# A change to a kernel

A Trainium2 kernel in Tile. Each change is traced through the code before it is run; then its result is given, and at the end why.

## The inputs

From the reference program:

~~~python
D_MODEL = 1024
BATCH = 1
SEQ = 512
DEPTH = 2
HEAD_DIM = 64
N_HEADS = D_MODEL // HEAD_DIM
MIX_WIDTH = N_HEADS * HEAD_DIM
NSA_HEADS = N_HEADS // 2
NSA_KV = 2
NSA_GROUP = NSA_HEADS // NSA_KV
FOX_HEADS = N_HEADS // 4
SB_HEADS = N_HEADS - NSA_HEADS - FOX_HEADS
ROPE_DIM = HEAD_DIM // 4
ROPE_THETA = 500000.0
CMP_LEN = 32
CMP_STRIDE = 16
CMP_HIDDEN = 2 * HEAD_DIM
SEL_LEN = 64
SEL_TOPN = 16
WINDOW = 512
FORCE_SCORE = 1.0e4
Q_BLOCK = 128
SEL_Q_BLOCK = 64
N_GROUPS = 4
EXPERTS_PER_GROUP = 8
N_EXPERTS = N_GROUPS * EXPERTS_PER_GROUP
EXPERT_TOPK = 2
D_EXPERT = D_MODEL // 2
MOE_CHUNK = 256
EPS = 1e-6
NEG = -1e30
KV_W = NSA_KV * HEAD_DIM
IN_SIZES = (NSA_HEADS * HEAD_DIM, KV_W, KV_W, KV_W, KV_W, KV_W, KV_W, NSA_HEADS * 3,
            FOX_HEADS * HEAD_DIM, FOX_HEADS * HEAD_DIM, FOX_HEADS * HEAD_DIM, FOX_HEADS,
            SB_HEADS * HEAD_DIM, SB_HEADS * HEAD_DIM, SB_HEADS * HEAD_DIM)
D_IN = sum(IN_SIZES)
_drawn_inputs = setup_inputs
def setup_inputs(seed: int = 0) -> dict:
    key = jax.random.key(seed)
    ks = jax.random.split(key, 24)
    L, D = DEPTH, D_MODEL
    def nrm(k, shape, s):
        return s * jax.random.normal(k, shape, jnp.float32)
    return {
        'x': nrm(ks[0], (BATCH, SEQ, D), 1.0),
        'c': nrm(ks[1], (BATCH, D), 1.0),
        'norm1_g': 1.0 + nrm(ks[2], (L, D), 0.02),
        'norm2_g': 1.0 + nrm(ks[3], (L, D), 0.02),
        'ada_w': nrm(ks[4], (L, D, 6 * D), 0.5 * D ** -0.5),
        'ada_b': nrm(ks[5], (L, 6 * D), 0.02),
        'w_in': nrm(ks[6], (L, D, D_IN), D ** -0.5),
        'b_forget': 2.0 + nrm(ks[7], (L, FOX_HEADS), 0.1),
        'cmp_pos_k': nrm(ks[8], (L, CMP_LEN, HEAD_DIM), 0.1),
        'cmp_w1_k': nrm(ks[9], (L, CMP_LEN * HEAD_DIM, CMP_HIDDEN), (CMP_LEN * HEAD_DIM) ** -0.5),
        'cmp_w2_k': nrm(ks[10], (L, CMP_HIDDEN, HEAD_DIM), CMP_HIDDEN ** -0.5),
        'cmp_pos_v': nrm(ks[11], (L, CMP_LEN, HEAD_DIM), 0.1),
        'cmp_w1_v': nrm(ks[12], (L, CMP_LEN * HEAD_DIM, CMP_HIDDEN), (CMP_LEN * HEAD_DIM) ** -0.5),
        'cmp_w2_v': nrm(ks[13], (L, CMP_HIDDEN, HEAD_DIM), CMP_HIDDEN ** -0.5),
        'out_norm_g': 1.0 + nrm(ks[14], (L, MIX_WIDTH), 0.02),
        'w_out': nrm(ks[15], (L, MIX_WIDTH, D), MIX_WIDTH ** -0.5),
        'router_group_w': nrm(ks[16], (L, D, N_GROUPS), D ** -0.5),
        'router_group_b': nrm(ks[17], (L, N_GROUPS), 0.01),
        'router_expert_w': nrm(ks[18], (L, D, N_EXPERTS), D ** -0.5),
        'router_expert_b': nrm(ks[19], (L, N_EXPERTS), 0.01),
        'expert_w1': nrm(ks[20], (L, N_EXPERTS, D, D_EXPERT), D ** -0.5),
        'expert_w3': nrm(ks[21], (L, N_EXPERTS, D, D_EXPERT), D ** -0.5),
        'expert_w2': nrm(ks[22], (L, N_EXPERTS, D_EXPERT, D), D_EXPERT ** -0.5),
        'final_g': 1.0 + nrm(ks[23], (D,), 0.02),
    }
def setup_inputs(seed=0):
    import zlib
    import numpy as np
    out = dict(_drawn_inputs(seed))
    spreads = {}
    factors = {'norm1_g': 4.274,
     'norm2_g': 3.572,
     'b_forget': 5.503,
     'cmp_pos_k': 8.0,
     'out_norm_g': 4.489,
     'router_group_b': 8.0,
     'router_expert_b': 7.085,
     'final_g': 2.903}
    for name, (base, spread) in spreads.items():
        noise = np.random.default_rng([zlib.crc32(name.encode()), seed]).standard_normal(out[name].shape)
        drawn = base * np.exp(spread * noise) if base else spread * noise
        out[name] = __import__('jax').numpy.asarray(drawn.astype(out[name].dtype))
    for name, factor in factors.items():
        out[name] = (out[name] * factor).astype(out[name].dtype)
    return out
~~~

## The kernel

This version passes the check below. Parts that the changes do not touch are left out, as marked.

~~~python
import math
from contextlib import ExitStack
import numpy as np
import concourse.bass as bass
import concourse.tile as tile
from concourse import mybir
from concourse.bass import ds
F32 = mybir.dt.float32
F32R = mybir.dt.float32r
BF = mybir.dt.bfloat16
I32 = mybir.dt.int32
AF = mybir.ActivationFunctionType
OP = mybir.AluOpType
AX = mybir.AxisListType.X
PSUM = bass.MemoryType.PSUM
D, S, L = 1024, 512, 2
NE, DE = 32, 512
EPS = 1e-6
NEG = -1e30
NK = D // 128
NT = S // 128
THETA = 500000.0
LOG_EXP = "natural_log_exp_and_others"
C_ID, C_SEL, C_PM, C_VALID, C_COS, C_SIN, C_CCOS, C_CSIN, C_TRI, C_IOTA, C_I16 = (
    0, 128, 129, 130, 131, 643, 1155, 1219, 1283, 1411, 1476)
C_ONE = C_TRI + 127
CF_W = 1492
B_ID, B_CAU, B_STR, B_CMP, B_LT, B_BLK, B_FOX, B_E32 = 0, 128, 256, 384, 512, 640, 768, 1280
CB_W = 1344
S_N1, S_N2, S_ON, S_RB, S_BF, S_PE, S_WR, S_W2K, S_W2V, S_ADA = (
    0, 8, 16, 24, 60, 64, 96, 384, 512, 576)
SM_W = 608
MOD = {"sh1": 0, "sc1": 1, "g1": 2, "sh2": 3, "sc2": 4, "g2": 5}
def constants():
# ... lines 35 to 39 left out
    def tables(pos):
        ang = pos.astype(np.float32)[None, :] * inv[d % 8].astype(np.float32)[:, None]
        c, s = np.cos(ang), np.sin(ang)
        c[d >= 16] = 1.0
        s[d < 8] *= -1
        s[d >= 16] = 0.0
        return c, s
    cf[:, C_COS:C_COS + 512], cf[:, C_SIN:C_SIN + 512] = tables(np.arange(512))
    end = np.tile(np.arange(32) * 16 + 31, 2)
    cf[:, C_CCOS:C_CCOS + 64], cf[:, C_CSIN:C_CSIN + 64] = tables(end)
    cf[:, C_TRI:C_TRI + 128] = p[:, None] <= p[None, :]
    cf[:, C_IOTA:C_IOTA + 65] = np.arange(65)
    cf[:, C_PM] = p % 64 + 1
    cf[::32, C_SEL] = 1.0
    cf[:, C_VALID] = p >= 31
    cf[:, C_I16:C_I16 + 16] = np.arange(16)
    cb = np.zeros((128, CB_W), np.float32)
    k = np.arange(128)
    cb[:, B_ID:B_ID + 128] = np.eye(128)
    cb[:, B_CAU:B_CAU + 128] = np.where(k[None, :] > p[:, None], NEG, 0.0)
    cb[:, B_STR:B_STR + 128] = np.where(k[None, :] >= p[:, None], NEG, 0.0)
    n = np.arange(32)
    for i in range(4):
        bad = (16 * n[None, :] + 31 > 128 * i + p[:, None]) | (n[None, :] == 31)
        cb[:, B_CMP + 32 * i:B_CMP + 32 * i + 32] = np.where(bad, NEG, 0.0)
    cb[:, B_LT:B_LT + 128] = p[:, None] < k[None, :]
    cb[:, B_BLK:B_BLK + 128] = ((p[:, None] // 64) == (k[None, :] // 64)) / 64.0
    for h in range(4):
        cb[h, B_FOX + 128 * h:B_FOX + 128 * h + 128] = 1.0
        cb[32 + h, B_FOX + 128 * h:B_FOX + 128 * h + 128] = 1.0
    e = np.arange(32)
    cb[e, B_E32 + e] = 1.0
    cb[e, B_E32 + 32 + (e ^ 1)] = 1.0
    return cf, cb
RING, RING2 = 3, 5
BUFS = {"L": 18, "W": 8, "P": 4, "o": 6, "us": 4}
SLOTS = {"ring": RING, "ring2": RING2}
ROT = [i ^ 8 if i < 16 else i for i in range(32)]
ADA = (0, 50)
UNITS = ("sb", "nsa", "fox")
class K:
    def __init__(self, ctx, tc, a, taps=None, layers=(0, 1), moe=True):
        self.ctx, self.tc, self.nc, self.a = ctx, tc, tc.nc, a
        self.taps = taps or {}
        self.layers, self.moe_on = layers, moe
        self.P = ctx.enter_context(tc.tile_pool(name="persist", bufs=1))
        self.free = {"ring": RING}
        self.pools = {"ring": ctx.enter_context(tc.tile_pool(name="ring", bufs=RING))}
        self.tiles, self.todo = {}, []
        self.pend = None
        self.flip = 0
        self.plan()
        self.run()
    def steps(self, l):
        first = l == self.layers[0]
        ada = [("ada", l, nm, c) for nm in ("g1", "sh2", "sc2", "g2") for c in range(2)]
        if first and len(self.layers) > 1:
            ada += [("ada", 1, nm, c) for nm in ("sh1", "sc1") for c in range(2)]
        st = [("ada", l, nm, c) for c in range(2) for nm in ("sc1", "sh1")] if first else []
        st += [("ln",), ("v", 2), ("qk", 6), ("qk", 7)]
        rest = self.order()
        at = [round(ADA[0] + (ADA[1] - ADA[0]) * i / len(ada)) for i in range(len(ada))]
        for i, x in enumerate(rest):
            st.append(x)
            while at and at[0] <= i:
                st.append(ada.pop(0))
                at.pop(0)
        return st + ada
    def order(self):
        nsa = lambda pr: [("nsa",)] * 8
        return ([("sb",)] * 9 + [("v", 0), ("qk", 2), ("qk", 3), ("qk", 0), ("cmp",), ("qk", 1), ("wo", (6, 7))]
                + nsa(0) + [("qk", 4)] + nsa(1) + [("qk", 5)] + nsa(2) + [("v", 1)] + nsa(3) + [("nsa",)]
                + [("fox",)] * 9 + [("wo", (0, 1)), ("router",), ("wo", (2, 3, 4)), ("wo", (5,))])
    def plan(self):
        a, t = self.a, self.todo
        for l in self.layers:
            for s in self.steps(l):
                if s[0] == "ada":
                    _, m, nm, c = s
                    col = MOD[nm] * 1024 + c * 512
                    for h in range(2):
                        src = a["ada_w"][m].rearrange("(k p) n -> p k n", p=128)[:, 4 * h:4 * h + 4, col:col + 512]
                        t.append((("ada", m, nm, c, h), src, [128, 4, 512]))
                elif s[0] == "qk":
                    t.append((("wqk", l, s[1]), a["wqk"][l, s[1]], [128, NK, 256]))
# ... lines 125 to 128 left out
                elif s[0] == "cmp":
                    for kv in "kv":
                        src = a["cmp_w1_" + kv][l].rearrange("(m p) n -> p m n", p=128)
                        t.append((("cmp", l, kv), src, [128, 16, 128]))
                elif s[0] == "wo":
                    for k in s[1]:
                        t.append((("wo", l, k), a["w_out"][l, 128 * k:128 * k + 128, :], [128, D]))
            if self.moe_on:
                for e in range(NE):
                    for h in range(2):
                        for w in ("w1", "w3"):
                            src = a["expert_" + w][l, e].rearrange("(k p) n -> p k n", p=128)[:, 4 * h:4 * h + 4, :]
                            t.append(((w, l, e, h), src, [128, 4, 512]))
                    for h in range(2):
                        src = a["expert_w2"][l, e].rearrange("(k p) n -> p k n", p=128)[:, 2 * h:2 * h + 2, :]
                        t.append((("w2", l, e, h), src, [128, 2, 1024]))
        self.next = 0
    def pump(self):
        while self.next < len(self.todo):
            key, src, shape = self.todo[self.next]
            own = key[0] in ("w1", "w2", "w3") and key[1] == self.layer
            pool = next((p for p, n in self.free.items() if n and (p == "ring" or own)), None)
            if pool is None:
                return
            self.next += 1
            self.free[pool] -= 1
            x = self.pools[pool].tile(shape, F32, name="ring_" + "_".join(map(str, key)), tag=pool, bufs=SLOTS[pool])
            self.nc.sync.dma_start(out=x, in_=src)
            self.tiles[key] = x, pool
    def get(self, *key):
        if key not in self.tiles:
            self.pump()
        return self.tiles[key][0]
    def done(self, *key):
        self.free[self.tiles.pop(key)[1]] += 1
        self.pump()
    def tap(self, name, ap):
        if name in self.taps:
            self.nc.sync.dma_start(out=self.taps[name], in_=ap)
    def ev(self, out, in_):
        self.flip ^= 1
        if self.flip:
            self.nc.scalar.copy(out, in_)
        else:
            self.nc.vector.tensor_copy(out, in_)
    def split(self, hi, lo, x, he=None, le=None):
        (he or self.nc.scalar.copy)(hi, x)
        (le or self.nc.vector).tensor_sub(lo, x, hi)
    def t4(self, tag, shape, dt, name):
        return (self.P if tag == "L" else self.M).tile(shape, dt, name=name, tag=tag, bufs=BUFS[tag])
    def bank(self, name="bank"):
        if self.nb == 8:
            tag = "up" if name == "up" else "b"
        else:
            tag = "T" if name in ("T", "Sc", "hn", "lg", "cmp_p", "cmp_q", "cmp_r") else "pj"
        return self.ps.tile([128, 512], F32, name=name, tag=tag, bufs={"b": 6, "up": 2, "T": 2, "pj": 2}[tag])
    def banks2(self, name):
        return self.ps.tile([128, 2, 512], F32, name=name, tag="S", bufs=2)
    def run(self):
# ... lines 188 to 190 left out
        self.cT = P.tile([128, NK], F32, name="cT")
        nc.gpsimd.dma_start(out=self.cT, in_=a["c"])
        self.x = P.tile([128, NT, D], F32, name="x")
        self.cf = P.tile([128, CF_W], F32, name="cf")
# ... lines 195 to 199 left out
        for l in self.layers:
            self.layer = l
            with ExitStack() as c:
                self.M = c.enter_context(self.tc.tile_pool(name=f"mix{l}", bufs=1, reuse_waits="tile"))
                self.ps = c.enter_context(self.tc.tile_pool(name=f"mps{l}", bufs=1, space=PSUM, reuse_waits="tile"))
                self.nb = 4
                self.mixer()
            if self.moe_on:
                with ExitStack() as c:
                    self.M = c.enter_context(self.tc.tile_pool(name=f"moe{l}", bufs=1, reuse_waits="tile"))
                    self.ps = c.enter_context(self.tc.tile_pool(name=f"eps{l}", bufs=1, space=PSUM, reuse_waits="tile"))
                    self.nb = 8
                    self.pools["ring2"], self.free["ring2"] = self.M, RING2
                    self.moe()
                    del self.pools["ring2"], self.free["ring2"]
        self.final()
    def consts(self):
        nc, P, a = self.nc, self.P, self.a
        self.ones_bf = P.tile([128, 128], BF, name="ones_bf")
        nc.vector.memset(self.ones_bf, 1.0)
        self.ident = self.cf[:, C_ID:C_ID + 128]
        self.eps = P.tile([128, 1], F32, name="eps")
        nc.vector.memset(self.eps, EPS)
        e = P.tile([128, NK], F32, name="silu_e")
        nc.scalar.activation(e, self.cT, AF.Exp, scale=-1.0)
        nc.vector.tensor_scalar_add(e, e, 1.0)
        nc.vector.reciprocal(e, e)
        nc.vector.tensor_mul(self.cT, self.cT, e)
    def late(self):
        nc, P, a = self.nc, self.P, self.a
        load = lambda out, in_: self.tc.keep_in_program_order(nc.gpsimd.dma_start(out=out, in_=in_))
        self.cbf = P.tile([128, B_BLK], BF, name="cbf")
        self.cr = P.tile([128, CB_W - B_BLK], F32R, name="cr")
        for o, out in ((0, self.cbf), (B_BLK, self.cr)):
            w = out.shape[1]
            cb = self.t4("L", [128, w], F32, "cb")
            load(cb, a["cb"][:, o:o + w])
            nc.vector.tensor_copy(out, cb)
# ... lines 238 to 240 left out
    def smalls(self, l, load=None):
        nc = self.nc
        load = load or nc.gpsimd.dma_start
        if l not in self.sm:
            self.sm[l] = self.P.tile([128, SM_W], F32, name=f"sm{l}")
            load(out=self.sm[l], in_=self.a["sm"][l])
            self.gr[l] = self.P.tile([128, 512], F32, name=f"gr{l}")
            for i in range(4):
                load(out=self.gr[l][32 * i:32 * i + 1, :], in_=self.a["adag"][l, i:i + 1, :])
            self.mods[l] = self.P.tile([128, 32], F32, name=f"mods{l}")
    def ada(self, l, nm, c):
        nc = self.nc
        self.ada_flush()
        s = self.M.tile([128, 512], F32, name="ada_s")
        one = self.cf[:, C_SEL:C_SEL + 1]
        if l == self.layers[0] and nm in ("sh1", "sc1"):
            p = self.bank("ada_p")
            for h in range(2):
                w = self.get("ada", l, nm, c, h)
                for j in range(4):
                    nc.tensor.matmul(p[32 * j:32 * j + 32, :], self.cT[:, 4 * h + j:4 * h + j + 1].to_broadcast([128, 32]),
                                     w[:, j, :], start=h == 0, stop=h == 1, skip_group_check=True,
                                     tile_position=(0, 32 * j))
                self.done("ada", l, nm, c, h)
            nc.scalar.copy(s, p)
# ... lines 266 to 280 left out
    def ada_flush(self):
        if self.pend:
            self.ada_sum(*self.pend)
            self.pend = None
    def ada_sum(self, l, nm, c, s, one):
        nc = self.nc
        q = self.bank("ada_q")
        if nm in ("g1", "g2"):
            i = 32 * ({"g1": 0, "g2": 2}[nm] + c)
            nc.tensor.matmul(q, one.to_broadcast([128, 128]), s, start=True, stop=True)
            r = self.gr[l][i:i + 1, :]
            nc.vector.tensor_add(r, r, q[i:i + 1, :])
            return
        i = {"sh1": 0, "sc1": 1, "sh2": 2, "sc2": 3}[nm]
        for j in range(4):
            nc.tensor.matmul(q[:, j:j + 1], s[:, 128 * j:128 * j + 128], one,
                             start=j == 0, stop=j == 3, skip_group_check=True)
        o = 8 * i + 4 * c
        m = self.mods[l][:, o:o + 4]
# ... lines 300 to 303 left out
    def gate_rows(self, l, g, out):
        for c in range(2):
            i = 32 * ({"g1": 0, "g2": 2}[g] + c)
            p = self.bank("gb_p")
            self.nc.tensor.matmul(p, self.cf[i:i + 1, C_SEL:C_SEL + 1].to_broadcast([1, 128]), self.gr[l][i:i + 1, :], start=True, stop=True,
                                  tile_position=(i, 0))
            if g == "g1":
                self.ev(out[:, 512 * c:512 * c + 512], p)
            else:
                for b in range(2):
                    self.ev(out[64 * b:64 * b + 64, b ^ c, :], p[64 * b:64 * b + 64, :])
    def rstd(self, t, junk, table=False):
        nc = self.nc
        ss = self.M.tile([128, 2], F32, name="ss", bufs=4)
        nc.scalar.activation(junk, self.x[:, t, :], AF.Square, accum_out=ss[:, 0:1])
        if table:
            self.tc.keep_in_program_order(nc.scalar.preload_act_table_set(LOG_EXP))
        nc.scalar.activation(ss[:, 1:2], ss[:, 0:1], AF.Ln, scale=1.0 / D, bias=self.eps)
        nc.scalar.activation(ss[:, 1:2], ss[:, 1:2], AF.Exp, scale=-0.5)
        return ss[:, 1:2]
    def add_to_x(self, p, t, c):
        x = self.x[:, t, 512 * c:512 * c + 512]
        self.nc.vector.tensor_add(x, x, p)
# ... lines 327 to 348 left out
    def ln1(self, l):
# ... lines 350 to 352 left out
        n1 = {}
        self.h = [self.t4("L", [128, 2, 512], F32R, f"h{k}") for k in range(NK)]
        def norm(pr):
            for t in (2 * pr, 2 * pr + 1):
                n1[t] = self.t4("P", [128, D], F32, "nrm")
                nc.vector.tensor_scalar_mul(n1[t], self.x[:, t, :], self.rstd(t, n1[t], t == 0))
        def turn(pr, kh):
# ... lines 360 to 365 left out
            for k in range(4):
                kk = 4 * kh + k
                f = self.us((128, 256))
                nc.vector.tensor_scalar(f, p[:, k, :], mods[:, 8 + kk:9 + kk], mods[:, kk:kk + 1], op0=OP.mult, op1=OP.add)
                h = self.h[kk]
                self.split(h[:, 0, r], h[:, 1, r], f, le=nc.gpsimd if k % 2 else nc.vector)
        for i in range(2):
# ... lines 373 to 378 left out
    def us(self, shape=(128, 512), dt=F32):
        return self.M.tile(list(shape), dt, name="us", bufs=BUFS["us"])
    def proj_qk(self, l, c):
        nc, M = self.nc, self.M
        w = self.get("wqk", l, c)
        kind = ("q", "q", "z", "k", "q", "k", "q", "k")[c]
        if kind == "z":
            self.Z = self.t4("L", [128, 4, 32, 8], F32, "Z")
        pre = self.banks2("pj2") if c >= 6 else None
        for s in range(2):
            parts = []
            for h in range(2):
                wh = self.t4("W", [128, 4, 128], F32R, "wh")
                wl = self.t4("W", [128, 4, 128], F32R, "wl")
                self.split(wh, wl, w[:, 4 * h:4 * h + 4, 128 * s:128 * s + 128], le=nc.gpsimd)
                parts.append((wh, wl))
# ... lines 395 to 400 left out
            if kind == "z":
                nc.scalar.copy(u.rearrange("p (q t) -> p q t", q=2), p.rearrange("p (t q) -> p q t", q=2))
                for g in range(2):
                    z = self.Z[:, 2 * s + g].rearrange("p n m -> p (n m)")
                    for q in range(2):
                        nc.sync.dma_start(out=z[64 * q:64 * q + 64], in_=u[64 * g:64 * g + 64, 256 * q:256 * q + 256])
                continue
            nc.scalar.activation(u, p, AF.Identity, scale=0.125 if kind == "q" else 1.0)
            if c < 4:
# ... lines 410 to 413 left out
                nc.vector.tensor_add(u, u, r)
            hl = self.t4("L", [128, 2, 512], F32R, f"{kind}{c}{s}")
            self.split(hl[:, 0, :], hl[:, 1, :], u)
            if kind == "q":
# ... lines 418 to 421 left out
    def proj_v(self, l, g):
        nc, M = self.nc, self.M
        W = 284 if g == 0 else 256
        if g == 0:
            v = M.tile([128, NT, W], F32, name="v0")
        else:
            v = self.t4("L", [128, NT, W], F32, f"v{g}")
        parts = []
        for h in range(2 if g == 0 else 1):
            w = self.get("wv", l, g, h)
            for j in range(0, w.shape[1], 2):
                wh = self.t4("W", [128, 2, W], F32R, "vh")
                wl = self.t4("W", [128, 2, W], F32R, "vl")
                self.split(wh, wl, w[:, j:j + 2, :], le=nc.gpsimd)
                parts.append((wh, wl))
# ... lines 437 to 452 left out
        if g == 0:
            self.gp1 = M.tile([128, NT, 24], F32, name="gp1")
# ... lines 455 to 458 left out
    def forget(self, l):
        nc, M = self.nc, self.M
        f = M.tile([128, NT, 4], F32, name="fx")
        nc.vector.tensor_add(f, self.V[0][:, :, 280:284], self.sm[l][:, None, S_BF:S_BF + 4].to_broadcast([128, NT, 4]))
        e = M.tile([128, NT, 4], F32, name="fe")
# ... lines 464 to 469 left out
        for t in range(NT):
            if t < NT - 1:
                n = 512 - 128 * (t + 1)
                nc.tensor.matmul(p[0:4, 128 * (t + 1):512], f[:, t, :], self.cf[:, C_ONE:C_ONE + 1].to_broadcast([128, n]),
                                 start=t == 0, stop=False, skip_group_check=True)
            nc.tensor.matmul(p[0:4, 128 * t:128 * t + 128], f[:, t, :], self.cf[:, C_TRI:C_TRI + 128],
                             start=False, stop=True, skip_group_check=True)
        self.fr = M.tile([128, 512], F32R, name="fr")
        nc.vector.memset(self.fr.bitcast(F32), 0.0)
# ... lines 479 to 481 left out
    def compress(self, l):
        nc, M, sm = self.nc, self.M, self.sm[l]
        X = [self.t4("L", [128, 4, 8, 32], F32, f"X{h}") for h in range(2)]
# ... lines 485 to 493 left out
        for m in range(8):
            for h in range(2):
                for c in range(4):
                    nc.tensor.matmul(p[32 * c:32 * c + 32, 0:128], X[h][:, c, m, :], w[c // 2][:, 8 * h + m, :],
                                     start=m == 0 and h == 0, stop=m == 7 and h == 1, skip_group_check=True,
                                     tile_position=(0, 32 * c))
        for kv in "kv":
            self.done("cmp", l, kv)
        e = M.tile([128, 128], F32, name="cmp_e", tag="cp", bufs=2)
# ... lines 503 to 508 left out
        h = M.tile([128, 128], F32, name="cmp_h", tag="cp", bufs=2)
# ... lines 510 to 513 left out
        r = self.bank("cmp_r")
        nc.tensor.matmul(r[:, 0:64], sm[:, S_W2K:S_W2K + 128], h[:, 0:64], start=True, stop=True)
        for g in range(2):
            nc.tensor.matmul(r[:, 64 + 64 * g:128 + 64 * g],
                             h4[:, g].rearrange("p a n -> p (a n)"),
                             sm[:, S_W2V:S_W2V + 64], start=False, stop=True, skip_group_check=True)
        u = M.tile([128, 64], F32, name="cmp_u")
        nc.scalar.copy(u, r[:, 0:64])
        self.cv = M.tile([128, 2, 64], F32, name="cv")
        nc.vector.tensor_copy(self.cv, r[:, 64:192].rearrange("p (g d) -> p g d", g=2))
        rot = M.tile([128, 64], F32, name="cmp_rot")
# ... lines 525 to 528 left out
        self.ck = M.tile([128, 2, 64], F32R, name="ck")
# ... lines 530 to 549 left out
    def transposed(self, p, i):
        pt = self.bank("T")
        n = 128 * (i + 1)
        for kt in range(i + 1):
            self.nc.tensor.transpose(pt[:, 128 * kt:128 * kt + 128], p[:, 128 * kt:128 * kt + 128], self.ident)
        o = self.M.tile([128, 512], F32, name="PT", bufs=4)
        self.ev(o[:, :n], pt[:, :n])
        return o
    def softmax(self, s, i, gate=None):
        nc, M = self.nc, self.M
        n = 128 * (i + 1)
        m = M.tile([128, 4], F32, name="sm_m", bufs=4)
        nc.vector.tensor_reduce(m[:, 0:2], s[:, :, :n], AX, OP.max, negate=True)
        p = self.t4("P", [128, 2, 512], F32, "Pm")
        for j in range(2):
            nc.scalar.activation(p[:, j, :n], s[:, j, :n], AF.Exp, bias=m[:, j:j + 1], accum_out=m[:, 2 + j:3 + j])
# ... lines 566 to 571 left out
    def units(self, us, score, out):
        pend = None
        for u in us:
            s = self.banks2("S")
            p = score(s, *u)
            if pend is not None:
                out(*pend)
            pend = (s, p) + u
            yield
        out(*pend)
    def weighted(self, s, p, i, v):
        pts = [self.transposed(p[:, b, :], i) for b in range(2)]
        for kt in range(i + 1):
            for b in range(2):
                self.nc.tensor.matmul(s[64 * b:64 * b + 64, 0, 0:128], v(kt, b), pts[b][:, 128 * kt:128 * kt + 128],
                                      start=kt == 0, stop=kt == i, skip_group_check=True, tile_position=(0, 64 * b))
        return s[:, 0, 0:128]
    def nsa(self, l):
        nc, M = self.nc, self.M
        cmp, o = {}, {}
        def score(s, pr, i, j):
            if pr % 2 == 0 and j == 0:
                cmp[i] = self.nsa_cmp(pr, i)
            self.scores(s, i, self.Q[pr // 2, pr % 2], self.Kt[3, j], B_CAU)
            g = 6 * pr + 1 + j
            return self.softmax(s, i, self.gp1[:, i, g:g + 4:3])
        def out(s, p, pr, i, j):
# ... lines 599 to 601 left out
            O = self.weighted(s, p, i, lambda kt, b: self.V[0][:, kt, 128 * j + 64 * b:128 * j + 64 * b + 64])
            if j == 0:
                for b in range(2):
                    h = 32 * (2 * (pr % 2) + b)
                    nc.tensor.matmul(O[64 * b:64 * b + 64, :], self.cv[h:h + 32, b, :], cmp[i][h:h + 32, :],
                                     start=False, stop=True, skip_group_check=True, tile_position=(h, 64 * b))
                nc.scalar.copy(c, O)
            else:
# ... lines 610 to 613 left out
    def nsa_cmp(self, pr, i):
        nc, M = self.nc, self.M
        s = self.bank("Sc")
        for b in range(2):
            q = self.Q[pr // 2, b]
            for j, (x, y) in enumerate(((0, 0), (0, 1), (1, 0))):
                nc.tensor.matmul(s[:, 64 * b:64 * b + 64], q[:, x, 128 * i:128 * i + 128], self.ck[:, y, :],
                                 start=b == 0 and j == 0, stop=False, skip_group_check=True)
        nc.tensor.matmul(s[:, :128], self.cbf[:, B_ID:B_ID + 128],
                         self.cbf[:, None, B_CMP + 32 * i:B_CMP + 32 * i + 32].to_broadcast([128, 4, 32]),
                         start=False, stop=True, skip_group_check=True)
        s3 = s[:, :128].rearrange("p (h n) -> p h n", h=4)
        m = M.tile([128, 8], F32, name="cm", bufs=2)
        nc.vector.tensor_reduce(m[:, 0:4], s3, AX, OP.max)
        p = M.tile([128, 4, 32], F32, name="cp", bufs=2)
# ... lines 629 to 638 left out
        o = M.tile([128, 128], F32, name="cpt", bufs=5)
        nc.vector.tensor_copy(o, t[:, :128])
        return o
    def pair_out(self, c):
        o = {}
        def out(s, p, pr, i):
            if i == 0:
                o[0] = self.o32()
            v = self.V[1 if c == 4 else 2]
            O = self.weighted(s, p, i, lambda kt, b: v[:, kt, 128 * pr + 64 * b:128 * pr + 64 * b + 64])
            self.nc.scalar.copy(o[0][:, 128 * i:128 * i + 128], O)
            if i == NT - 1:
                self.head_norm(o[0], c + pr)
        return out
    def fox(self, l):
        def score(s, pr, i):
            self.scores(s, i, self.Q[4, pr], self.Kt[5, pr], B_CAU, fox=2 * pr)
            return self.softmax(s, i)
        return self.units([(pr, i) for pr in range(2) for i in range(NT)], score, self.pair_out(4))
    def sb(self, l):
        nc = self.nc
        ones = self.cf[:, C_ONE:C_ONE + 1]
        def score(s, pr, i):
            n = 128 * (i + 1)
            self.scores(s, i, self.Q[6, pr], self.Kt[7, pr], B_STR)
            p = self.t4("P", [128, 2, 512], F32, "Pm")
            c = self.t4("P", [128, 2, 512], F32, "sbc")
            nc.scalar.activation(p[:, :, :n], s[:, :, :n], AF.Abs)
            nc.scalar.activation(p[:, :, :n], p[:, :, :n], AF.Exp, scale=-1.0)
# ... lines 668 to 676 left out
    def o32(self):
        return self.t4("o", [128, 512], F32, "o32")
    def head_norm(self, o, pr):
        nc, M = self.nc, self.M
        sq = M.tile([128, 512], F32, name="PT", bufs=4)
        nc.scalar.activation(sq, o, AF.Square)
        hl = self.t4("P", [128, 2, 512], F32R, "hilo")
        self.split(hl[:, 0, :], hl[:, 1, :], sq)
        p = self.bank("hn")
# ... lines 686 to 693 left out
    def out_proj(self, l, ks):
        nc = self.nc
        last = ks == (5,)
        if ks[0] == 6:
            self.gb = self.t4("L", [128, D], F32, "gb1")
            self.gate_rows(l, "g1", self.gb)
        oh, parts = {}, {}
        for k in ks:
            w = self.get("wo", l, k)
            nc.gpsimd.tensor_mul(w, w, self.gb)
            oh[k] = self.t4("L", [128, 2, 512], F32R, f"oh{k}")
            self.split(oh[k][:, 0, :], oh[k][:, 1, :], self.O[k])
        for c in range(2):
            for k in ks:
                parts[k, c] = self.t4("W", [128, 512], F32R, "woh"), self.t4("W", [128, 512], F32R, "wol")
                self.split(*parts[k, c], self.tiles["wo", l, k][0][:, 512 * c:512 * c + 512], le=nc.gpsimd)
            if not last:
# ... lines 711 to 723 left out
    def out_tile(self, t, c, oh, parts):
        nc = self.nc
        p = self.bank("po")
        for n, k in enumerate(oh):
            for i, (x, y) in enumerate(((0, 0), (1, 0), (0, 1))):
                nc.tensor.matmul(p, oh[k][:, x, 128 * t:128 * t + 128], parts[k, c][y], start=n == 0 and i == 0,
                                 stop=n == len(oh) - 1 and i == 2)
        self.add_to_x(p, t, c)
    def router(self, l):
        nc, sm, mods = self.nc, self.sm[l], self.mods[l]
        p = self.bank("rb")
        for k in range(NK):
            nc.tensor.matmul(p[:, :36], mods[:, 16 + k:17 + k].to_broadcast([128, 128]),
                             sm[:, S_WR + 36 * k:S_WR + 36 * k + 36], start=k == 0, stop=k == NK - 1)
        b = sm[:, S_RB:S_RB + 36]
        nc.vector.tensor_add(b, b, p[:, :36])
        w = sm[:, S_WR:S_WR + 288].rearrange("p (k c) -> p k c", k=NK)
        nc.vector.tensor_mul(w, w, mods[:, 24:32, None].to_broadcast([128, NK, 36]))
    def moe(self):
        l = self.layer
        self.route(l, self.lo)
        self.experts(l, self.nh, self.nl)
    def moe_in(self, t):
        nc, M, sm = self.nc, self.M, self.sm[self.layer]
        if t == 0:
            self.nh, self.nl = [], []
            self.lo = self.P.tile([128, NT, 36], F32, name="lo")
        x = self.x[:, t, :]
        nh, nl = self.t4("L", [128, D], F32R, f"nh{t}"), self.t4("L", [128, D], F32R, f"nl{t}")
        xt = self.t4("L", [128, NK, 128], F32, "xT")
        r = self.rstd(t, nh)
        p = self.banks2("xT_p")
        for h in range(2):
# ... lines 757 to 763 left out
        nc.vector.scalar_tensor_tensor(self.lo[:, t, :], p[:, :36], r, sm[:, S_RB:S_RB + 36], op0=OP.mult, op1=OP.add)
        nc.scalar.activation(nh, x, AF.Copy, scale=r)
        nc.vector.scalar_tensor_tensor(nl, x, r, nh, op0=OP.mult, op1=OP.subtract)
        self.nh.append(nh)
        self.nl.append(nl)
    def first(self, oh, d, n):
        nc = self.nc
        nc.vector.scalar_tensor_tensor(oh, d, 0.0, self.desc[:, None, :n].to_broadcast([128, NT, n]),
                                       op0=OP.is_equal, op1=OP.mult)
        c = self.M.tile([128, NT, 1], F32, name="fm", bufs=2)
        nc.vector.tensor_reduce(c, oh, AX, OP.max)
        nc.vector.tensor_tensor(oh, oh, c.to_broadcast([128, NT, n]), op=OP.is_equal)
    def less_max(self, out, x, n, m):
        self.nc.vector.tensor_reduce(m, x, AX, OP.max)
        self.nc.vector.tensor_sub(out, x, m.to_broadcast([128, NT, n]))
    def route(self, l, lo):
        nc, M, cf = self.nc, self.M, self.cf
        sc = lambda name, *shape: M.tile([128] + list(shape), F32, name=name)
# ... lines 782 to 799 left out
        sel = M.tile([128, NT, 32], BF, name="selb")
        nc.vector.tensor_add(sel, oh[0], oh[1])
        p = self.bank("rank")
        for t in range(NT):
            for u in range(t + 1):
                lhs = self.cbf[:, B_LT:B_LT + 128] if u == t else self.ones_bf
                nc.tensor.matmul(p[:, 32 * t:32 * t + 32], lhs, sel[:, u, :], start=t == 0, stop=u == t,
                                 skip_group_check=True)
        for u in range(NT):
            nc.tensor.matmul(p[:, 128:160], self.ones_bf, sel[:, u, :], start=False, stop=u == NT - 1,
                             skip_group_check=True)
        self.rank = sc("rankm", NT, 32)
        nc.vector.scalar_tensor_tensor(self.rank, p[:, :128].rearrange("p (t e) -> p t e", t=NT), 1.0, sel,
# ... lines 813 to 828 left out
    def places(self):
        nc, M = self.nc, self.M
        q = self.bank("rankT")
        for t in range(NT):
            nc.tensor.transpose(q[0:32, 128 * t:128 * t + 128], self.rank[:, t, :], self.ident)
        self.rankT = M.tile([32, 512], F32R, name="rankT")
        nc.vector.tensor_copy(self.rankT, q[0:32, :])
    def chunks(self):
        nc, M, cf, cnt = self.nc, self.M, self.cf, self.cnt
        sc = lambda name, *shape: M.tile([128] + list(shape), F32, name=name)
        thr = sc("thr", 7)
        nc.vector.tensor_scalar_mul(thr, cf[:, C_IOTA + 1:C_IOTA + 8], 64.0)
        gt = M.tile([128, 32, 7], F32, name="gt", tag="us", bufs=BUFS["us"])
        nc.vector.tensor_tensor(gt, cnt[:, :, None].to_broadcast([128, 32, 7]), thr[:, None, :].to_broadcast([128, 32, 7]),
                                op=OP.is_gt)
        ex = sc("ex", 32)
        nc.vector.tensor_reduce(ex, gt, AX, OP.add)
        end = sc("end", 32)
        one = sc("one", 32)
        nc.vector.memset(one, 1.0)
        nc.vector.tensor_tensor_scan(end, one, ex, 0.0, OP.mult, OP.add)
        le = M.tile([128, 16, 32], F32, name="le", tag="us", bufs=BUFS["us"])
        i16 = cf[:, C_I16:C_I16 + 16]
        nc.vector.tensor_tensor(le, end[:, None, :].to_broadcast([128, 16, 32]), i16[:, :, None].to_broadcast([128, 16, 32]),
                                op=OP.is_le)
        ce, cs = sc("ce", 16), sc("cs", 16)
        nc.vector.tensor_reduce(ce, le, AX, OP.add)
        nc.vector.tensor_mul(le, le, ex[:, None, :].to_broadcast([128, 16, 32]))
        nc.vector.tensor_reduce(cs, le, AX, OP.add)
        nc.vector.tensor_sub(cs, i16, cs)
        self.cbase = sc("cbase", 16)
        nc.vector.tensor_scalar(self.cbase, cs, 64.0, 65.0, op0=OP.mult, op1=OP.add)
        nc.vector.tensor_scalar_min(ce, ce, 31.0)
        self.ci = M.tile([128, 17], I32, name="ci")
        nc.vector.tensor_copy(self.ci[:, 0:16], ce)
        nc.vector.tensor_copy(self.ci[:, 16:17], end[:, 31:32])
    def experts(self, l, nh, nl):
        nc, M = self.nc, self.M
        mods = self.mods[l][:, 16:32]
        G, XE, SC, U, F, H, Y = {}, {}, {}, {}, {}, {}, {}
        def onehot(q):
            G[q] = self.t4("L", [128, NT, 4, 64], F32R, "G")
            for t in range(NT):
                nc.vector.tensor_tensor(G[q][:, t], self.rank[:, t, 4 * q:4 * q + 4, None].to_broadcast([128, 4, 64]),
                                        self.cf[:, None, C_IOTA + 1:C_IOTA + 65].to_broadcast([128, 4, 64]), op=OP.is_equal)
        def weights(q):
            p = self.bank("wc")
            for j in range(4):
                for t in range(NT):
                    nc.tensor.matmul(p[64:128, j:j + 1], G[q][:, t, j, :].bitcast(F32),
                                     self.wt[:, t, 4 * q + j:4 * q + j + 1], start=j == 0 and t == 0, stop=t == NT - 1,
                                     skip_group_check=True, tile_position=(0, 64))
            SC[q] = M.tile([128, 4], F32, name="wsc", bufs=2)
            nc.vector.memset(SC[q][0:64, :], 1.0)
            nc.vector.tensor_copy(SC[q][64:128, :], p[64:128, 0:4])
        def gather(q, i):
            if i == 0:
                XE[q] = [self.t4("L", [128, 4, 256], F32, "xeT") for _ in range(2)]
            p = self.bank("xg")
            for k in (2 * i, 2 * i + 1):
                r = p[:, 256 * (k % 2):256 * (k % 2) + 256]
                for t in range(NT):
                    for j, x in enumerate((nh, nl)):
                        nc.tensor.matmul(r, x[t][:, 128 * k:128 * k + 128], G[q][:, t].rearrange("p e s -> p (e s)"),
                                         start=t == 0 and j == 0, stop=t == NT - 1 and j == 1, skip_group_check=True)
                nc.scalar.activation(XE[q][k // 4][:, k % 4, :], r, AF.Identity, scale=mods[:, 8 + k:9 + k], bias=mods[:, k:k + 1])
        def up(e, hs=(0, 1)):
# ... lines 896 to 899 left out
            for h in hs:
                w = [self.get(x, l, e, h) for x in ("w1", "w3")]
                for kk in range(4):
                    k = 4 * h + kk
                    for b in range(2):
                        nc.tensor.matmul(p[64 * b:64 * b + 64, :], XE[q][k // 4][:, k % 4, 64 * j:64 * j + 64], w[b][:, kk, :],
                                         start=k == 0, stop=k == 7, skip_group_check=True, tile_position=(0, 64 * b))
                for x in ("w1", "w3"):
                    self.done(x, l, e, h)
            if 1 in hs:
                F[e] = M.tile([128, 512], F32, name="F", bufs=2)
                nc.scalar.activation(F[e], p, AF.Copy, scale=SC[q][:, j:j + 1])
        def act(e):
            p = self.bank("fT")
            for f in range(4):
                nc.tensor.transpose(p[:, 128 * f:128 * f + 128], F[e][:, 128 * f:128 * f + 128], self.ident)
            p3 = p.rearrange("p (f s) -> p f s", f=4)
            s = M.tile([128, 4, 64], F32, name="sil", bufs=2)
            nc.scalar.activation(s, p3[:, :, 0:64], AF.Silu)
            H[e] = M.tile([128, 4, 64], F32, name="hT", bufs=2)
            nc.vector.tensor_mul(H[e], s, p3[:, :, 64:128])
        def down(e):
            p = self.bank("down")
            pr, o = divmod(e, 2)
            if o == 0:
                Y[pr] = [self.t4("L", [128, 2, 512], F32R, nm) for nm in ("Yh", "Yl")]
            for h in range(2):
                w = self.get("w2", l, e, h)
                for ff in range(2):
                    f = 2 * h + ff
                    for b in range(2):
                        c = b ^ o
                        nc.tensor.matmul(p[64 * b:64 * b + 64, :], H[e][:, f, :], w[:, ff, 512 * c:512 * c + 512],
                                         start=f == 0, stop=f == 3, skip_group_check=True, tile_position=(0, 64 * b))
                self.done("w2", l, e, h)
            y = M.tile([128, 512], F32, name="us", bufs=BUFS["us"])
            nc.vector.tensor_mul(y, p, self.gb[:, o, :])
            for b in range(2):
                r, c = slice(64 * b, 64 * b + 64), b ^ o
                self.split(Y[pr][0][r, c, :], Y[pr][1][r, c, :], y[r, :])
        def scatter(pr):
            e = 2 * pr
            st = []
            for c in range(2):
                p = self.bank("sb")
                o = B_E32 - B_BLK + 32 * c + e
                w = M.tile([32, 2, 64], F32R, name="rsel", bufs=2)
                nc.vector.tensor_copy(w, self.cr[0:32, o:o + 2, None].to_broadcast([32, 2, 64]))
                nc.tensor.matmul(p, w.rearrange("p a b -> p (a b)"), self.rankT, start=True, stop=True)
                s = M.tile([128, 512], F32R, name="S", bufs=4)
                nc.vector.tensor_scalar(s, p, self.cf[:, C_PM:C_PM + 1], None, op0=OP.is_equal)
                st.append(s)
            for t in range(NT):
                for c in range(2):
                    p = self.bank("sc")
                    for j in range(2):
                        nc.tensor.matmul(p, st[c][:, 128 * t:128 * t + 128], Y[pr][j][:, c, :], start=j == 0, stop=j == 1)
                    self.add_to_x(p, t, c)
        onehot(0)
        for h in range(2):
            gather(0, 2 * h)
            gather(0, 2 * h + 1)
            if h:
                weights(0)
            up(0, (h,))
        for e in range(NE):
            q, j = divmod(e, 4)
            if e:
                up(e)
            if j == 0 and q < 7:
                onehot(q + 1)
            if e:
                down(e - 1)
            act(e)
            if q < 7:
                if j == 0:
                    weights(q + 1)
                gather(q + 1, j)
            if e == 0:
                self.places()
                self.gb = M.tile([128, 2, 512], F32, name="gb2")
                self.gate_rows(l, "g2", self.gb)
            if e == 3:
                self.chunks()
            if e >= 2 and e % 2 == 0:
                scatter(e // 2 - 1)
        down(NE - 1)
        scatter(NE // 2 - 1)
        self.overflow(l, nh, nl)
        self.tap("x2", self.x)
    def overflow(self, l, nh, nl):
        nc, M, a = self.nc, self.M, self.a
        mods = self.mods[l][:, 16:32]
        n = nc.values_load(self.ci[0:1, 16:17], min_val=0, max_val=15)
        with self.tc.For_i(0, n, 1) as i:
            e = nc.values_load(self.ci[0:1, ds(i, 1)], engines=[mybir.EngineType.SP, mybir.EngineType.DVE],
                               min_val=0, max_val=31)
            r = M.tile([128, NT, 2], F32, name="ov_r")
            nc.vector.tensor_scalar(r[:, :, 0:1], self.rank[:, :, ds(e, 1)], self.cbase[:, ds(i, 1)], None, op0=OP.subtract)
            nc.vector.tensor_copy(r[:, :, 1:2], self.wt[:, :, ds(e, 1)])
            G = self.t4("L", [128, NT, 2, 64], F32R, "ov_G")
            for t in range(NT):
                nc.vector.tensor_tensor(G[:, t], r[:, t, 0:1, None].to_broadcast([128, 2, 64]),
                                        self.cf[:, None, C_IOTA:C_IOTA + 64].to_broadcast([128, 2, 64]), op=OP.is_equal)
            p = self.bank("wc")
            for t in range(NT):
                nc.tensor.matmul(p[64:128, 0:1], G[:, t, 0, :].bitcast(F32), r[:, t, 1:2], start=t == 0, stop=t == NT - 1,
                                 tile_position=(0, 64))
            sc = M.tile([128, 4], F32, name="wsc", bufs=2)
            nc.vector.memset(sc[0:64, 0:1], 1.0)
            nc.vector.tensor_copy(sc[64:128, 0:1], p[64:128, 0:1])
            xe = M.tile([128, NK, 64], F32, name="ov_x", tag="F", bufs=2)
            for k in range(NK):
                p = self.bank("xg")
                for t in range(NT):
                    for j, x in enumerate((nh, nl)):
                        nc.tensor.matmul(p[:, 0:64], x[t][:, 128 * k:128 * k + 128], G[:, t, 0, :],
                                         start=t == 0 and j == 0, stop=t == NT - 1 and j == 1)
                nc.scalar.activation(xe[:, k, :], p[:, 0:64], AF.Identity, scale=mods[:, 8 + k:9 + k], bias=mods[:, k:k + 1])
            p = self.bank("up")
            for h in range(2):
                for b, x in enumerate(("expert_w1", "expert_w3")):
                    w = M.tile([128, 4, 512], F32, name="ov_w", tag="ring2", bufs=RING2)
                    src = a[x][l][ds(e, 1)].rearrange("o (k p) n -> p (o k) n", p=128)
                    nc.sync.dma_start(out=w, in_=src[:, 4 * h:4 * h + 4, :])
                    for kk in range(4):
                        k = 4 * h + kk
                        nc.tensor.matmul(p[64 * b:64 * b + 64, :], xe[:, k, :], w[:, kk, :], start=k == 0, stop=k == 7,
                                         skip_group_check=True, tile_position=(0, 64 * b))
            f = M.tile([128, 512], F32, name="F", bufs=2)
            nc.scalar.activation(f, p, AF.Copy, scale=sc[:, 0:1])
            p = self.bank("fT")
            for k in range(4):
                nc.tensor.transpose(p[:, 128 * k:128 * k + 128], f[:, 128 * k:128 * k + 128], self.ident)
            p3 = p.rearrange("p (f s) -> p f s", f=4)
            s = M.tile([128, 4, 64], F32, name="sil", bufs=2)
            nc.scalar.activation(s, p3[:, :, 0:64], AF.Silu)
            hT = M.tile([128, 4, 64], F32, name="hT", bufs=2)
            nc.vector.tensor_mul(hT, s, p3[:, :, 64:128])
            p = self.bank("down")
            for h in range(2):
                w = M.tile([128, 2, 1024], F32, name="ov_w", tag="ring2", bufs=RING2)
                src = a["expert_w2"][l][ds(e, 1)].rearrange("o (k p) n -> p (o k) n", p=128)
                nc.sync.dma_start(out=w, in_=src[:, 2 * h:2 * h + 2, :])
                for ff in range(2):
                    k = 2 * h + ff
                    for b in range(2):
                        nc.tensor.matmul(p[64 * b:64 * b + 64, :], hT[:, k, :], w[:, ff, 512 * b:512 * b + 512],
                                         start=k == 0, stop=k == 3, skip_group_check=True, tile_position=(0, 64 * b))
            y = M.tile([128, 512], F32, name="ov_y", tag="F", bufs=2)
            nc.vector.tensor_mul(y, p, self.gb[:, 0, :])
            p = self.bank("ST")
            for t in range(NT):
                nc.tensor.transpose(p[:, 128 * t:128 * t + 128], G[:, t].rearrange("p a s -> p (a s)").bitcast(F32), self.ident)
            st = M.tile([128, 512], F32, name="ov_st", tag="us", bufs=BUFS["us"])
            nc.vector.tensor_copy(st, p)
            for t in range(NT):
                for c in range(2):
                    r = slice(64 * c, 64 * c + 64)
                    p = self.bank("sc")
                    nc.tensor.matmul(p, st[r, 128 * t:128 * t + 128], y[r, :], start=True, stop=True, tile_position=(64 * c, 0))
                    self.add_to_x(p, t, c)
    def final(self):
        nc = self.nc
        with self.tc.tile_pool(name="fin", bufs=1, reuse_waits="tile") as self.M:
            fg = self.M.tile([128, D], F32, name="fg")
            nc.gpsimd.dma_start(out=fg, in_=self.a["fg"])
            for t in range(NT):
                o = self.M.tile([128, D], F32, name="fo", bufs=4)
                r = self.rstd(t, o, t == 0)
                nc.vector.scalar_tensor_tensor(o, self.x[:, t, :], r, fg, op0=OP.mult, op1=OP.mult)
                nc.sync.dma_start(out=self.a["out"][128 * t:128 * t + 128, :], in_=o)
def layout(i):
    g = {k: np.asarray(v) for k, v in i.items()}
    cf, cb = constants()
    r = {"x": g["x"].reshape(S, D), "c": np.ascontiguousarray(g["c"].reshape(NK, 128).T), "cf": cf, "cb": cb}
    for n in ("ada_w", "expert_w1", "expert_w3", "expert_w2", "cmp_w1_k", "cmp_w1_v"):
        r[n] = g[n]
    w = g["w_in"].reshape(L, NK, 128, -1)
    o = np.cumsum([0, 512, 128, 128, 128, 128, 128, 128, 24, 256, 256, 256, 4, 256, 256, 256])
    qa, kc, vc, ks, vs, kw, vw, ga, qb, kb, vb, fb, qc, kcc, vcc = [w[..., o[j]:o[j + 1]] for j in range(15)]
    pairs = lambda v, ax: np.ascontiguousarray(np.swapaxes(
        v.reshape(v.shape[:ax] + (2, 4, v.shape[ax] // 8) + v.shape[ax + 1:]), ax, ax + 1)).reshape(v.shape)
    qa, ga = pairs(qa, 3), pairs(ga, 3)
    r["w_out"] = np.concatenate([pairs(g["w_out"][:, :512], 1), g["w_out"][:, 512:]], axis=1)
    on = np.concatenate([pairs(g["out_norm_g"][:, :512], 1), g["out_norm_g"][:, 512:]], axis=1)
    qk = np.concatenate([qa, kc, vc, ks, kw, qb, kb, qc, kcc], axis=-1)
    r["wqk"] = np.ascontiguousarray(qk.reshape(L, NK, 128, 8, 256).transpose(0, 3, 2, 1, 4))
# ... lines 1088 to 1106 left out
def kernel(**inputs):
# ... lines 1108 to 1111 left out
    for name, v in layout(inputs).items():
        arrays["in_" + name] = v
        args[name] = nc.dram_tensor("in_" + name, v.shape, F32, kind="ExternalInput").ap()
    args["out"] = nc.dram_tensor("out_x", (S, D), F32, kind="ExternalOutput").ap()
# ... lines 1116 to 1120 left out
~~~

## The check

Each version is built for the chip and then run in the instruction-level simulator with its race detector on. The run must end, and the outputs must be finite and agree with the reference within bounds. A version can fail by a data race, a semaphore race, a deadlock, NaN or inf, wrong values, a read of memory that it has not written, or a refusal by the build. The simulator fills memory that was never written with NaN and refuses most reads of bytes that still belong to an earlier tile. Tile gives a tile its slot at its first write; tiles of one tag take their slots in the order in which the code first writes them, while other ready work may be reordered; a deadlock over slots is found when the kernel is built.

## Change 1, to the kernel above

~~~diff
--- before.py
+++ after.py
@@ -76,6 +76,7 @@
 SLOTS = {"ring": RING, "ring2": RING2}
 ROT = [i ^ 8 if i < 16 else i for i in range(32)]
 ADA = (0, 50)
+OV = 28
 UNITS = ("sb", "nsa", "fox")
 class K:
     def __init__(self, ctx, tc, a, taps=None, layers=(0, 1), moe=True):
@@ -983,9 +984,10 @@
                 self.chunks()
             if e >= 2 and e % 2 == 0:
                 scatter(e // 2 - 1)
+            if e == OV:
+                self.overflow(l, nh, nl)
         down(NE - 1)
         scatter(NE // 2 - 1)
-        self.overflow(l, nh, nl)
         self.tap("x2", self.x)
     def overflow(self, l, nh, nl):
         nc, M, a = self.nc, self.M, self.a
@@ -1017,13 +1019,13 @@
                                          start=t == 0 and j == 0, stop=t == NT - 1 and j == 1)
                 nc.scalar.activation(xe[:, k, :], p[:, 0:64], AF.Identity, scale=mods[:, 8 + k:9 + k], bias=mods[:, k:k + 1])
             p = self.bank("up")
-            for h in range(2):
+            for h in range(4):
                 for b, x in enumerate(("expert_w1", "expert_w3")):
-                    w = M.tile([128, 4, 512], F32, name="ov_w", tag="ring2", bufs=RING2)
+                    w = self.t4("L", [128, 2, 512], F32, "ov_w")
                     src = a[x][l][ds(e, 1)].rearrange("o (k p) n -> p (o k) n", p=128)
-                    nc.sync.dma_start(out=w, in_=src[:, 4 * h:4 * h + 4, :])
-                    for kk in range(4):
-                        k = 4 * h + kk
+                    nc.sync.dma_start(out=w, in_=src[:, 2 * h:2 * h + 2, :])
+                    for kk in range(2):
+                        k = 2 * h + kk
                         nc.tensor.matmul(p[64 * b:64 * b + 64, :], xe[:, k, :], w[:, kk, :], start=k == 0, stop=k == 7,
                                          skip_group_check=True, tile_position=(0, 64 * b))
             f = M.tile([128, 512], F32, name="F", bufs=2)
@@ -1037,15 +1039,13 @@
             hT = M.tile([128, 4, 64], F32, name="hT", bufs=2)
             nc.vector.tensor_mul(hT, s, p3[:, :, 64:128])
             p = self.bank("down")
-            for h in range(2):
-                w = M.tile([128, 2, 1024], F32, name="ov_w", tag="ring2", bufs=RING2)
+            for k in range(4):
+                w = self.t4("L", [128, 1, D], F32, "ov_w")
                 src = a["expert_w2"][l][ds(e, 1)].rearrange("o (k p) n -> p (o k) n", p=128)
-                nc.sync.dma_start(out=w, in_=src[:, 2 * h:2 * h + 2, :])
-                for ff in range(2):
-                    k = 2 * h + ff
-                    for b in range(2):
-                        nc.tensor.matmul(p[64 * b:64 * b + 64, :], hT[:, k, :], w[:, ff, 512 * b:512 * b + 512],
-                                         start=k == 0, stop=k == 3, skip_group_check=True, tile_position=(0, 64 * b))
+                nc.sync.dma_start(out=w, in_=src[:, k:k + 1, :])
+                for b in range(2):
+                    nc.tensor.matmul(p[64 * b:64 * b + 64, :], hT[:, k, :], w[:, 0, 512 * b:512 * b + 512],
+                                     start=k == 0, stop=k == 3, skip_group_check=True, tile_position=(0, 64 * b))
             y = M.tile([128, 512], F32, name="ov_y", tag="F", bufs=2)
             nc.vector.tensor_mul(y, p, self.gb[:, 0, :])
             p = self.bank("ST")
~~~

### Trace

**Step 1. The hunks.**
- Hunk 1 adds the constant `OV = 28`, a Python integer.
- Hunk 2 moves `self.overflow(l, nh, nl)` from after `scatter(NE // 2 - 1)` to the end of trip e = 28 of the expert loop. It comes while many tiles are live, among them `XE[7]`, `SC[7]`, `H[28]`, ring and ring2 weights, and `self.x`.
- Hunk 3 (`expert_w1`, `expert_w3`): `ov_w` moves from `M`, tag ring2, shape [128, 4, 512], to `P`, tag L, shape [128, 2, 512]. The loop over h goes from 2 to 4 trips, with `k = 2 * h + kk`.
- Hunk 4 (`expert_w2`): `ov_w` becomes an L tile [128, 1, D], with one k per trip for four trips.

**Step 2. Are the loop's inputs written by e = 28?** `self.chunks()` runs at e = 3 and writes `self.ci` and `self.cbase`. `self.gb` is filled by `gate_rows` at e = 0. `self.rank` is written in `route`, before `experts` starts; the lines for `wt` are left out, but `weights(0)` already reads `self.wt` before the loop. `nh` and `nl` are the function's arguments. Each input precedes trip 28 by many trips.

**Step 3. Indices of hunk 3.** `src` is [128, 8, 512]. The first trip h = 0 takes 0:2 with k = 0, 1. Trip h = 2 takes 4:6 with k = 4, 5. The last, h = 3, takes 6:8 with k = 6, 7. `start=k == 0` occurs once for each b, and `stop=k == 7` once. For each b, k runs 0..7 in order. The b = 0 group writes partitions 0–63 and b = 1 writes 64–127, so they are in different quadrants. The Trainium skill's PSUM page says groups in different quadrants of one bank are independent, so the second `start` does not clear the first group's bits. `xe[:, k, :]` is [128, 64], and `w[:, kk, :]` is [128, 512] with kk in 0, 1. In bounds.

**Step 4. Indices of hunk 4.** `src` is [128, 4, 1024], and `src[:, k:k + 1, :]` is [128, 1, 1024], equal to `w`. k runs 0, 1, 2, 3; `w[:, 0, 512 * b:512 * b + 512]` takes columns 0–511 and 512–1023. `hT[:, k, :]` is the same block f = k as before. The old `2 * h + ff` visited the same four values in the same order, so the sums match.

**Step 5. Does an L slot grow?** `[128, 2, 512]` F32 and `[128, 1, 1024]` F32 are each 4096 bytes per partition. `G`, [128, 4, 4, 64], already needs 4096. The slot stays the same size, so SBUF does not grow.

**Step 6. Are there L slots enough, or does the loop wait for a slot that only code after it releases?** `BUFS["L"]` is 18. At e = 28:
- `nh` and `nl` hold 4 + 4 = 8.
- `XE[7]` holds 2, and is read until `up(31)`.
- `G[7]` was last read by `gather(7, 3)` at e = 27, because `q < 7` is false at q = 7. It needs no slot past that.
- `Y[13]` has 2, written in `down(26)` and `down(27)`; `scatter(13)` reads it in trip 28, before the overflow call. `Y[14]` is not written until `down(28)` in trip 29.
- `XE[6]` ended with `up(27)`.

So 10 slots are held across the loop and 8 can be free. One trip needs `ov_G` (read last by the transposes into `ST`) plus `ov_w`: 1 held and 7 to rotate. There are 8 tiles in hunk 3 and 4 in hunk 4, 12 in all. The eighth `ov_w` takes the slot of the first, whose two matmuls come earlier in the body. No wait points past the loop.

**Step 7. `nh` and `nl` have their last reader inside the loop, and `ov_w` is written after that reader in the body. Could `ov_w` take a slot of `nh`, so trip 2 reads weights as tokens?** That would need the release of an outer tile to fall inside a loop that reads it again on each trip. The tiles were created outside, in `moe_in`, and their accessors include every trip. Tile's contract is that release depends on all accessors. No printed line puts a release in the body, and step 6 leaves 8 slots without theirs. This stays the riskiest access, with no line showing a fault.

**Step 8. Other shared tags with two slots, across the loop.**
- hT: `H[28]` is written by `act(28)` and read by `down(28)` in trip 29. It holds 1 of 2; `H[27]` ended in `down(27)`. The loop's single `hT` takes the other.
- wsc: `SC[7]` holds 1 of 2 for `up(29)`..`up(31)`; `SC[6]` ended with `up(27)`. The loop's `sc` takes the other.
- F: `F[28]` ended in `act(28)`. `ov_x`, `f`, `ov_y` pass through two slots; `ov_x` ends with the up matmuls, before `ov_y`.
- sil: `s` ended in `act(28)`.
- us, 4 slots: `y` of `down(27)` is split within the trip, so `ov_st` has one.

Each two-slot tag leaves the one slot that the body wants.

**Step 9. PSUM.** `up(28)` was read out by the scalar copy into `F[28]`, and `up(29)` comes after the loop, so both up banks are free. The six b banks hold `fT`, `down`, `sb` and `sc` results, all read within trip 28. Nothing accumulates across the loop.

**Step 10. Ring tiles.** At e = 28 `pump` has filled ring (3) and ring2 (5) with weights for later experts. The old `ov_w` on ring2 would have wanted slots held by `up(29)`'s weights. The new tiles no longer use that tag, so this wait is gone. The overflow body never calls `get`, `done` or `pump`, so `free` is unchanged. The prefetches were issued after the readers that freed their slots, all ahead of the loop. The SP queue therefore holds nothing that needs post-loop work before the loop's own loads.

**Step 11. Values and order on `self.x`.** `add_to_x` is an in-place VectorE sum. Overflow sums now precede those of `scatter(14)` and `scatter(15)`. Tile tracks the read and write of `x`, and the sums only change rounding order. Overflow handles ranks above 64 through `cbase`, independent of which experts have finished; the chunk for e = 30, say, needs `rank`, `wt`, `nh`, `nl`, `self.gb`, `mods` and DRAM weights.

**Step 12. Legality.** Loads are SP DMAs into SBUF over 128 partitions. The matmuls pair F32 `xe` or `hT` with F32 `w`, as each operand's declaration shows. `values_load` of `e` still names SP and DVE, the two engines whose instructions use `ds(e, 1)`.

**Step 13. Weighing.** Counts, indices, slots and banks all close. The riskiest new access is the write of `ov_w` into L slots while `nh`, `nl`, `XE[7]` are live; `BUFS = {"L": 18, ...}` against 10 held closes it. What remains is how Tile treats tiles live across a loop, where no printed line shows a fault. The forecast is that the version passes.

Verdict before the run: it passes the check (chance of passing: 82 in 100).

### Result

The version deadlocked.

~~~text
DeadlockException: Deadlock detected!
Tile rsel_7834 (needed by I-7835, InstTensorCopy from kernel.py::948) is waiting for a slot of tag 'rsel' (without tag= or offset=, a tile's tag is its name) of pool 'moe0' (bufs=2); all of that tag's slots are held by rsel_7724, rsel_7730.
Tile ov_G_7423 (needed by I-7397, BassTileLoopBlock from kernel.py::996) is waiting for a slot of tag 'L' of pool 'persist' (bufs=18); only 10 of that tag's slots are held (by nh0_4072, nh1_4112, nh2_4152, nh3_4182, nl0_4073, nl1_4113, nl2_4153, nl3_4183, xeT_6949, xeT_6950), but this control-flow block can't start until as many are free as its body uses.
Tile ring_w1_0_30_0_7620 (needed by I-7621, InstDMACopy from kernel.py::157) is waiting for a slot of tag 'ring2' of pool 'moe0' (bufs=5); all of that tag's slots are held by ring_w1_0_29_0_7293, ring_w1_0_29_1_7305, ring_w2_0_28_0_7242, ring_w2_0_28_1_7248, ring_w3_0_29_0_7295.
Tile ring_w3_0_30_1_7634 (needed by I-7635, InstDMACopy from kernel.py::157) is waiting for a slot of tag 'ring' of pool 'ring' (bufs=3); all of that tag's slots are held by ring_w2_0_29_0_7316, ring_w2_0_29_1_7322, ring_w3_0_29_1_7307.
If the tiles on a line above must be live at the same time, raise bufs= for their tag or give some of them another tag.
  line 1116, in kernel: with tile.TileContext(nc) as tc, ExitStack() as ctx:
~~~

## Trying a fix

The `ov_G_7423` line names the fault: the loop block from line 996 waits on tag 'L' with 10 of 18 slots held, `nh0..nh3`, `nl0..nl3` and two `xeT`. So 8 are free, and the block wants as many free as its body uses before it starts. Hunks 3 and 4 write 8 + 4 `ov_w` as L tiles beside `ov_G`: 13 tiles, more than the 8 free slots. Hunk 2 runs it while `XE[7]` waits for `up(29)` to `up(31)`, which follow the block. Step 6 let the tiles rotate through 7 slots. The rsel, ring and ring2 lines concern later trips' tiles. The body must write at most 8 L tiles. Rewriting 4 plus 2 named buffers leaves 7, needs no new space and keeps the early call.

~~~diff
--- before.py
+++ after.py
@@ -1020,7 +1020,8 @@
                 nc.scalar.activation(xe[:, k, :], p[:, 0:64], AF.Identity, scale=mods[:, 8 + k:9 + k], bias=mods[:, k:k + 1])
             p = self.bank("up")
+            wu = [self.t4("L", [128, 2, 512], F32, "ov_w") for _ in range(4)]
             for h in range(4):
                 for b, x in enumerate(("expert_w1", "expert_w3")):
-                    w = self.t4("L", [128, 2, 512], F32, "ov_w")
+                    w = wu[(2 * h + b) % 4]
                     src = a[x][l][ds(e, 1)].rearrange("o (k p) n -> p (o k) n", p=128)
                     nc.sync.dma_start(out=w, in_=src[:, 2 * h:2 * h + 2, :])
@@ -1040,6 +1041,7 @@
             nc.vector.tensor_mul(hT, s, p3[:, :, 64:128])
             p = self.bank("down")
+            wd = [self.t4("L", [128, 1, D], F32, "ov_w") for _ in range(2)]
             for k in range(4):
-                w = self.t4("L", [128, 1, D], F32, "ov_w")
+                w = wd[k % 2]
                 src = a["expert_w2"][l][ds(e, 1)].rearrange("o (k p) n -> p (o k) n", p=128)
                 nc.sync.dma_start(out=w, in_=src[:, k:k + 1, :])
~~~

The body now has 1 `ov_G`, 4 up buffers and 2 down buffers, 7 L tiles against 8 free slots. Each rewrite by DMA follows the matmuls that read the old contents, a dependency that Tile tracks. Sizes stay at 4096 bytes, so space does not grow. The remaining risk is a second shortage behind this one, in a two-slot tag or in the six b banks; the counts at e = 28 leave enough, so a pass is likely. Chance of passing: 83 in 100.

The patched version passed the check.

The run confirms that seven L tiles in the body fit beside the ten held; it does not test the four-plus-two split against others, and nothing was run on a chip. The patch cures the fault and keeps the early call; later weight loads wait for the matmuls that read the same buffer. The run of change 1 shows that a body with 13 L tiles could not use only 8 slots here; the original body wrote six `ov_w` on five ring2 slots, but five is all that tag has. The waiting `rsel` tile is not of a later trip: by its number it belongs to `scatter(15)`, which follows the last trip.

## Why change 1 failed

The rule comes from the message: a loop block starts only when as many slots of a tag are free as its body uses, not counting those that its tiles already hold (here those of `nh` and `nl`). Slots whose last reader is in the loop, or must run after it, cannot become free for that start.

In the original kernel the call came after `scatter(NE // 2 - 1)`, when the `xeT` tiles were finished, and its body had only `ov_G` on L. Its `ov_w` tiles outnumbered the ring2 slots and still built, so the demand is likely counted in slots, capped at the tag's `bufs`, and not in tiles.

On a chip. The build stops while the instructions are being ordered, so no program exists and nothing reaches a chip.

The trace in hindsight. Step 6 went wrong. It counted the held, free and body tiles correctly, then wrote "The eighth `ov_w` takes the slot of the first" and "No wait points past the loop". It assumed, without checking, that a loop body draws slots one tile at a time, as straight-line code does. The body is placed as one block whose slots have to be free at its start. The body's tiles and the later reads of `XE[7]` were both in the printed code; the block rule itself appears only in the message.

Step 13 repeated the fault: "`BUFS = {"L": 18, ...}` against 10 held closes it" compares the limit with the held tiles and leaves out the body's demand.

Step 10 closed the prefetch rings without asking what follows if the loop cannot start. Its "weights for later experts" is also inexact: in the message two ring2 slots hold the `w2` tiles of expert 28 itself, which `down(28)` reads in trip 29. Step 7's finding that `nh` and `nl` stay held agrees with the message. Step 8's last sentence is false for tag F, whose three body tiles use both slots and not one; both were free at the call, and the patched version passed with those lines unchanged.

To carry over. When a Tile loop is moved amid live tiles, or its body's tiles change tag, compare the slots the whole body uses per tag, beyond those that its tiles already hold, with those free at its start, not counting as free slots whose last reader is in the loop or must run after it.
